# Finer output groups with a separate weighted buffer in the closing norm, and a reordered attention schedule on TensorE and VectorE

A Trainium2 kernel in raw Bass, reviewed for correctness before it was run.

## The reference

~~~python
import math
import jax
import jax.numpy as jnp
from jax import lax
import numpy as np
D_MODEL = 1024
BATCH = 1
SEQ = 512
DEPTH = 1
HEAD_DIM = 64
DIL_CONFIGS = ((128, 1), (512, 4), (2048, 16))
N_DIL_GROUPS = 3
DIL_HEADS = 4
DIL_WIDTH = DIL_HEADS * HEAD_DIM
MOBA_HEADS = 8
MOBA_WIDTH = MOBA_HEADS * HEAD_DIM
MOBA_BLOCK = 256
MOBA_TOPK = 3
MOBA_QCHUNK = 16
RMS_EPS = 1e-6
NEG_INF = -1e30
SPLIT_SIZES = (N_DIL_GROUPS * 3 * DIL_WIDTH, DIL_WIDTH, 3 * MOBA_WIDTH, MOBA_WIDTH, D_MODEL, D_MODEL)
IN_COLS = N_DIL_GROUPS * 3 * DIL_WIDTH + DIL_WIDTH + 4 * MOBA_WIDTH + 2 * D_MODEL
kernel_name = 'hybrid_dilated_moba_gated'
def alibi_slopes(n):
    return jnp.asarray(2.0 ** (-8.0 * np.arange(1, n + 1) / n), dtype=jnp.float32)
def rmsnorm(x, g):
    xf = x.astype(jnp.float32)
    y = xf * lax.rsqrt(jnp.mean(xf * xf, axis=-1, keepdims=True) + RMS_EPS)
    return (y * g.astype(jnp.float32)).astype(x.dtype)
def dilated_band_attention(q, k, v, window, dilation, slopes):
    B, S, H, Dh = q.shape
    d = dilation
    blk = window // dilation
    L = S // d
    nb = -(-L // blk)
    lp = nb * blk
    def to_res(t):
        t = t.astype(jnp.float32).reshape(B, L, d, H, Dh).transpose(0, 3, 2, 1, 4)
        t = jnp.pad(t, ((0, 0), (0, 0), (0, 0), (0, lp - L), (0, 0)))
        return t.reshape(B, H, d, nb, blk, Dh)
    def with_prev(t):
        prev = jnp.pad(t[:, :, :, :-1], ((0, 0), (0, 0), (0, 0), (1, 0), (0, 0), (0, 0)))
        return jnp.concatenate([prev, t], axis=4)
    qb = to_res(q)
    kk = with_prev(to_res(k))
    vv = with_prev(to_res(v))
    s = jnp.einsum('bhrnqd,bhrnkd->bhrnqk', qb, kk) * (Dh ** -0.5)
    qi = jnp.arange(blk)[:, None]
    kj = jnp.arange(2 * blk)[None, :]
    rel = blk + qi - kj
    blk_id = jnp.arange(nb)[:, None, None]
    valid = (rel >= 0) & (rel <= blk) & ((blk_id > 0) | (kj >= blk))
    bias = -slopes[:, None, None] * (rel * d).astype(jnp.float32)
    s = jnp.where(valid[None, None, None], s + bias[None, :, None, None], NEG_INF)
    m = jnp.max(s, axis=-1, keepdims=True)
    p = jnp.exp(s - m)
    den = jnp.sum(p, axis=-1)
    o = jnp.einsum('bhrnqk,bhrnkd->bhrnqd', p, vv) / den[..., None]
    lse = m[..., 0] + jnp.log(den)
    o = o.reshape(B, H, d, lp, Dh)[:, :, :, :L].transpose(0, 3, 2, 1, 4).reshape(B, S, H, Dh)
    lse = lse.reshape(B, H, d, lp)[:, :, :, :L].transpose(0, 3, 2, 1).reshape(B, S, H)
    return o, lse
def moba_attention(q, k, v, slopes):
    B, S, H, Dh = q.shape
    blk = MOBA_BLOCK
    nb = -(-S // blk)
    sp = nb * blk
    qc = MOBA_QCHUNK
    nch = sp // qc
    topk = min(MOBA_TOPK, nb)
    scale = Dh ** -0.5
    def prep(t):
        t = jnp.pad(t.astype(jnp.float32), ((0, 0), (0, sp - S), (0, 0), (0, 0)))
        return t.transpose(0, 2, 1, 3)
    qp, kp, vp = prep(q), prep(k), prep(v)
    kb = kp.reshape(B, H, nb, blk, Dh)
    vb = vp.reshape(B, H, nb, blk, Dh)
    kmean = jnp.mean(kb, axis=3)
    gate = jnp.einsum('bhtd,bhnd->bhtn', qp, kmean)
    qblk = jnp.arange(sp) // blk
    past = jnp.arange(nb)[None, :] < qblk[:, None]
    gate = jnp.where(past, gate, NEG_INF)
    _, sel = lax.top_k(gate, topk)
    sel_ok = sel < qblk[None, None, :, None]
    def chunks(t):
        return jnp.moveaxis(t.reshape(B, H, nch, qc, *t.shape[3:]), 2, 0)
    bidx = jnp.arange(B)[:, None, None, None]
    hidx = jnp.arange(H)[None, :, None, None]
    m = slopes[None, :, None, None]
    koff = jnp.arange(blk)
    def one_chunk(args):
        q_c, sel_c, ok_c, ci = args
        t_pos = ci * qc + jnp.arange(qc)
        c = (ci * qc) // blk
        k_sel = kb[bidx, hidx, sel_c]
        v_sel = vb[bidx, hidx, sel_c]
        s_pos = sel_c[..., None] * blk + koff
        d_sel = (t_pos[:, None, None] - s_pos).astype(jnp.float32)
        s_sel = jnp.einsum('bhqd,bhqnkd->bhqnk', q_c, k_sel) * scale - m[..., None] * d_sel
        s_sel = jnp.where(ok_c[..., None], s_sel, NEG_INF)
        k_own = lax.dynamic_index_in_dim(kb, c, axis=2, keepdims=False)
        v_own = lax.dynamic_index_in_dim(vb, c, axis=2, keepdims=False)
        d_own = t_pos[:, None] - (c * blk + koff)[None, :]
        s_own = jnp.einsum('bhqd,bhkd->bhqk', q_c, k_own) * scale - m * d_own.astype(jnp.float32)
        s_own = jnp.where(d_own >= 0, s_own, NEG_INF)
        s_all = jnp.concatenate([s_sel.reshape(B, H, qc, topk * blk), s_own], axis=-1)
        p = jax.nn.softmax(s_all, axis=-1)
        p_sel = p[..., :topk * blk].reshape(B, H, qc, topk, blk)
        p_own = p[..., topk * blk:]
        return (jnp.einsum('bhqnk,bhqnkd->bhqd', p_sel, v_sel)
                + jnp.einsum('bhqk,bhkd->bhqd', p_own, v_own))
    out = lax.map(one_chunk, (chunks(qp), chunks(sel), chunks(sel_ok), jnp.arange(nch)))
    out = jnp.moveaxis(out, 0, 2).reshape(B, H, sp, Dh)[:, :, :S]
    return out.transpose(0, 2, 1, 3)
def hybrid_layer(x, norm_g, w_in, b_merge, w_pa, w_pb, w_out):
    B, S, _ = x.shape
    h = rmsnorm(x, norm_g)
    proj = jnp.einsum('bsd,dc->bsc', h, w_in)
    offs = [int(o) for o in np.cumsum(SPLIT_SIZES)[:-1]]
    a_qkv, z_a, b_qkv, z_b, r_a, r_b = jnp.split(proj, offs, axis=-1)
    a_qkv = a_qkv.reshape(B, S, N_DIL_GROUPS, 3, DIL_HEADS, HEAD_DIM)
    slopes_a = alibi_slopes(N_DIL_GROUPS * DIL_HEADS).reshape(N_DIL_GROUPS, DIL_HEADS)
    outs, lses = [], []
    for g, (window, dilation) in enumerate(DIL_CONFIGS):
        o, lse = dilated_band_attention(a_qkv[:, :, g, 0], a_qkv[:, :, g, 1], a_qkv[:, :, g, 2],
                                        window, dilation, slopes_a[g])
        outs.append(o)
        lses.append(lse)
    wts = jax.nn.softmax(jnp.stack(lses, axis=0), axis=0)
    attn_a = jnp.sum(wts[..., None] * jnp.stack(outs, axis=0), axis=0).reshape(B, S, DIL_WIDTH)
    y_a = jnp.einsum('bsc,cd->bsd', attn_a.astype(x.dtype) * jax.nn.silu(z_a), w_pa)
    b_qkv = b_qkv.reshape(B, S, 3, MOBA_HEADS, HEAD_DIM)
    attn_b = moba_attention(b_qkv[:, :, 0], b_qkv[:, :, 1], b_qkv[:, :, 2],
                            alibi_slopes(MOBA_HEADS)).reshape(B, S, MOBA_WIDTH)
    y_b = jnp.einsum('bsc,cd->bsd', attn_b.astype(x.dtype) * jax.nn.silu(z_b), w_pb)
    merged = (jax.nn.sigmoid(r_a + b_merge[:D_MODEL]) * y_a
              + jax.nn.sigmoid(r_b + b_merge[D_MODEL:]) * y_b)
    return x + jnp.einsum('bsd,de->bse', merged, w_out)
def setup_inputs(seed: int = 0) -> dict:
    key = jax.random.key(seed)
    ks = jax.random.split(key, 8)
    x = jax.random.normal(ks[0], (BATCH, SEQ, D_MODEL), jnp.float32)
    norm_g = 1.0 + 0.05 * jax.random.normal(ks[1], (DEPTH, D_MODEL), jnp.float32)
    w_in = jax.random.normal(ks[2], (DEPTH, D_MODEL, IN_COLS), jnp.float32) * D_MODEL ** -0.5
    b_merge = 0.1 * jax.random.normal(ks[3], (DEPTH, 2 * D_MODEL), jnp.float32)
    w_pa = jax.random.normal(ks[4], (DEPTH, DIL_WIDTH, D_MODEL), jnp.float32) * DIL_WIDTH ** -0.5
    w_pb = jax.random.normal(ks[5], (DEPTH, MOBA_WIDTH, D_MODEL), jnp.float32) * MOBA_WIDTH ** -0.5
    w_out = jax.random.normal(ks[6], (DEPTH, D_MODEL, D_MODEL), jnp.float32) * D_MODEL ** -0.5
    final_g = 1.0 + 0.05 * jax.random.normal(ks[7], (D_MODEL,), jnp.float32)
    return {'x': x, 'norm_g': norm_g, 'w_in': w_in, 'b_merge': b_merge,
            'w_pa': w_pa, 'w_pb': w_pb, 'w_out': w_out, 'final_g': final_g}
def reference(x, norm_g, w_in, b_merge, w_pa, w_pb, w_out, final_g):
    for layer in range(DEPTH):
        x = hybrid_layer(x, norm_g[layer], w_in[layer], b_merge[layer],
                         w_pa[layer], w_pb[layer], w_out[layer])
    return rmsnorm(x, final_g)
_drawn_inputs = setup_inputs
def setup_inputs(seed=0):
    import zlib
    import numpy as np
    out = dict(_drawn_inputs(seed))
    spreads = {}
    factors = {'norm_g': 3.942, 'b_merge': 8.0}
    for name, (base, spread) in spreads.items():
        noise = np.random.default_rng([zlib.crc32(name.encode()), seed]).standard_normal(out[name].shape)
        drawn = base * np.exp(spread * noise) if base else spread * noise
        out[name] = jnp.asarray(drawn.astype(out[name].dtype))
    for name, factor in factors.items():
        out[name] = (out[name] * factor).astype(out[name].dtype)
    return out
~~~

## The kernel before

This version passed the check below.

Parts that the change does not touch are left out, as marked.

~~~python
from contextlib import ExitStack
import concourse.bass as bass
from concourse import mybir
import numpy as np
F32 = mybir.dt.float32
F32R = mybir.dt.float32r
I32 = mybir.dt.int32
ALU = mybir.AluOpType
ACT = mybir.ActivationFunctionType
AX = mybir.AxisListType
P = 128
SEQ = 512
D = 1024
TT = SEQ // P
KT_D = D // P
HD = 64
HU = 4
UW = HU * HD
EPS = 1e-6
BIG = 1e32
BAND, QUAD, HEX, FULL = range(4)
UNITS = [BAND, QUAD, HEX, FULL, FULL]
STACKED = (BAND, FULL)
NU = len(UNITS)
NH = NU * HU
NDIL = 3
DIL = [1, 4, 16]
C_A = NDIL * 3 * UW
C_ZA = C_A
C_B = C_ZA + UW
C_ZB = C_B + 3 * 2 * UW
C_RA = C_ZB + 2 * UW
C_RB = C_RA + D
def slopes(n):
    return [float(np.float32(2.0 ** (-8.0 * (i + 1) / n))) for i in range(n)]
SLOPE = slopes(NDIL * HU) + slopes(2 * HU)
CHUNKS = []
# ... lines 38 to 44 left out
ND = D // P
for j in range(ND // 2):
    CHUNKS += [("ra", C_RA + 256 * j), ("rb", C_RB + 256 * j), ("y", 256 * j)]
NS = 2 * len(CHUNKS)
OUT_AT = len(CHUNKS) - 3
LOADS = [("w", c) for c in range(OUT_AT)] + [("out", 0), ("out", 1)] + \
        [("w", c) for c in range(OUT_AT, len(CHUNKS))] + [("out", 2), ("out", 3)]
NRAW = 3
WARM = 14
NRING = 4
LOAD_OF = {item: n for n, item in enumerate(LOADS)}
def step_kind(n):
    return CHUNKS[n // 2][0]
def unit_step(u, kind, j):
# ... lines 59 to 63 left out
def pbank(n):
    return n % 2
def stacks(n):
    return n < 6 * NU and step_kind(n) in "kq" and UNITS[n // 6] in STACKED
def last_user(n):
# ... lines 69 to 90 left out
def blocks(kind):
    out = []
    for i, (at, n) in enumerate(prow(kind)):
        for b in range(n // P):
            kt = b if kind == FULL else (i - n // P + 1 + b if kind == BAND else i)
            out.append((i, kt, at + P * b))
    return out
def minima(kind):
    if kind == FULL:
        return [(i, 1, i) for i in range(TT)]
    if kind == BAND:
        return [(0, 1, 0), (1, 1, 0), (2, 2, 1)]
    return [(0, TT, 0)]
class Head:
    pass
HEADS = []
_s = _m = _t = 0
for h in range(NH):
    x = Head()
    x.n, x.unit, x.kind = h, h // HU, UNITS[h // HU]
    x.local, x.pair, x.part = h % HU, (h % HU) // 2, HD * (h % 2)
    x.fills, x.rows, x.blocks, x.minima = fills(x.kind), prow(x.kind), blocks(x.kind), minima(x.kind)
    x.s0, x.m0, x.t0 = _s, _m, _t
    x.tfills = -(-len(x.blocks) // 4)
    _s, _m, _t = _s + len(x.fills), _m + len(x.minima), _t + x.tfills
    HEADS.append(x)
def scores_slot(h):
    return 6 * (h // HU + 1) + h % HU
SCORES = {scores_slot(h): h for h in range(NH)}
TURNS = {scores_slot(h) + 1: h for h in range(NH)}
VALUES = {scores_slot(h) + 2: h for h in range(NH)}
MISC = []
COEF = scores_slot(NDIL * HU - 1) + 3
# ... lines 124 to 126 left out
GATED_A = {NZ0 + 2: 0, NZ0 + 3: 1}
GATED_B = {NZ0 + 3 + c: c for c in range(4)}
GATED = [("a", 0), ("a", 1), ("b", 0), ("b", 1), ("b", 2), ("b", 3)]
assert COEF + 7 < NZ0 + 2
def gated_in(slot):
    return [n for n, (w, c) in enumerate(GATED)
            if (GATED_A if w == "a" else GATED_B).get(slot) == c]
def hybrid_layer_program(nc, x, norm_g, w_in, b_merge, w_pa, w_pb, w_out, final_g, out):
    stats_dram = nc.dram_tensor("stats_by_position", (SEQ, NDIL * 8), F32, kind="Internal").ap()
    top = ExitStack()
    with top:
        def sb(name, shape, dt, stack=top):
            return stack.enter_context(nc.sbuf_tensor(name, shape, dt))
        def sem(name):
            return top.enter_context(nc.semaphore(name))
        raw = sb("raw", [P, NRAW, 2048], F32)
        w_hi = sb("w_hi", [P, NRING, 1024], F32R)
        w_lo = sb("w_lo", [P, NRING, 1024], F32R)
        gat_hi = sb("gat_hi", [P, 6, SEQ], F32R)
        gat_lo = sb("gat_lo", [P, 6, SEQ], F32R)
        d_quad = sb("d_quad", [P, P], F32)
        d_hex = sb("d_hex", [P, P], F32)
        ident = sb("ident", [P, P], F32)
        vecs = sb("vecs", [24, P], F32)
        gb = sb("gb", [P, 24], F32)
        hbias = sb("hbias", [P, 16], F32)
        ss = sb("ss", [P, 16], F32)
        unread = sb("unread", [P, 1], F32)
        var = sb("var", [P, TT], F32)
        rvar = sb("rvar", [P, TT], F32)
        mean0 = sb("mean0", [P, TT], F32)
        rms = sb("rms", [P, TT], F32)
        rstd = sb("rstd", [P, 8], F32)
        dstack = ExitStack()
        d_full = sb("d_full", [P, 512], F32, dstack)
        d_band = sb("d_band", [P, 512], F32, dstack)
        dstack.close()
        fg = sb("fg", [P, D], F32)
        hstack = ExitStack()
        hT_hi = sb("hT_hi", [P, KT_D, SEQ], F32R, hstack)
        hT_lo = sb("hT_lo", [P, KT_D, SEQ], F32R, hstack)
        xstack = ExitStack()
        xs = sb("xs", [P, TT, D], F32, xstack)
        squares = sb("squares", [P, TT, D], F32, xstack)
        xstack.close()
        astack = ExitStack()
        probs = sb("probs", [P, 2, 1280], F32, astack)
        fstack = ExitStack()
        KTf = sb("KTf", [P, 2, 4 * SEQ], F32, fstack)
        QTf = sb("QTf", [P, 2, 2 * SEQ], F32, fstack)
        fstack.close()
        KTs = sb("KTs", [P, HU, 2, SEQ], F32R, astack)
        QTs = sb("QTs", [P, HU, SEQ], F32R, astack)
        Vs = sb("Vs", [P, 2, TT, UW], F32, astack)
        probsT = sb("probsT", [P, 1280], F32, astack)
        o_dil = sb("o_dil", [P, NDIL, TT, UW], F32, astack)
        o_full = sb("o_full", [P, TT, 2 * UW], F32, astack)
        zf = sb("zf", [P, 6, SEQ], F32, astack)
        dil_T = sb("dil_T", [P, 2, SEQ], F32, astack)
        stats = sb("stats", [P, TT, NDIL * 8], F32, astack)
        stats3 = sb("stats3", [P, NDIL * TT, NDIL, 8], F32, astack)
# ... lines 188 to 190 left out
        gsum = sb("gsum", [P, NDIL * TT, NDIL, HU], F32, astack)
        gtot = sb("gtot", [P, NDIL * TT, HU], F32, astack)
        grec = sb("grec", [P, NDIL * TT, HU], F32, astack)
        coef = sb("coef", [P, NDIL * TT, HU], F32, astack)
        fmin = sb("fmin", [P, 2 * HU, TT], F32, astack)
        fsum = sb("fsum", [P, 2 * HU, TT], F32, astack)
        frec = sb("frec", [P, 2 * HU, TT], F32, astack)
        astack.close()
        hstack.close()
        wo_b_hi = sb("wo_b_hi", [P, 3, D], F32R)
        wo_b_lo = sb("wo_b_lo", [P, 3, D], F32R)
        res = sb("res", [P, 2, D], F32)
        gate = sb("gate", [P, 4, SEQ], F32)
        wo_a_hi = sb("wo_a_hi", [P, 5, D], F32R)
        wo_a_lo = sb("wo_a_lo", [P, 5, D], F32R)
        mrg_hi = sb("mrg_hi", [P, ND, SEQ], F32R)
        mrg_lo = sb("mrg_lo", [P, ND, SEQ], F32R)
        ysum = sb("ysum", [P, 2, SEQ], F32)
        ps = top.enter_context(nc.psum_tensor("ps", [P, 8, 512], F32))
        def ybank(n):
            return SB if ysteps(n) % 2 == 0 else TB
        SB, TB, PVB, MB = 2, 4, 6, 7
        OUT_BANKS = [6, 7, 0, 1, 2, 3, 4, 5]
        x_in = [sem(f"x_in{i}") for i in range(TT)]
        vec_in = sem("vec_in")
        fg_in = sem("fg_in")
        raw_in = [sem(f"raw_in{i}") for i in range(NRAW)]
        first_half_in = [sem(f"first_half_in{i}") for i in range(2)]
        const_step = sem("const_step")
        consts_ready = sem("consts_ready")
        squared = sem("squared")
        act_chain = sem("act_chain")
        dve_chain = sem("dve_chain")
        var_ready = sem("var_ready")
        rstd_ready = sem("rstd_ready")
# ... lines 226 to 257 left out
        gated_hi = sem("gated_hi")
        gated_lo = sem("gated_lo")
        y_taken = sem("y_taken")
        merged = sem("merged")
        mrg_hi_ready = sem("mrg_hi_ready")
        mrg_lo_ready = sem("mrg_lo_ready")
        out_ready = sem("out_ready")
        res_in = [sem(f"res_in{i}") for i in range(2)]
        res_added = sem("res_added")
        res_squared = sem("res_squared")
        out_rms = sem("out_rms")
        out_done = sem("out_done")
        out_mean0 = sem("out_mean0")
        stored = [sem(f"stored{i}") for i in range(2)]
        w_in_t = w_in.rearrange("(k p) c -> p k c", p=P)
        w_pa_t = w_pa.rearrange("(k p) c -> p k c", p=P)
        w_pb_t = w_pb.rearrange("(k p) c -> p k c", p=P)
        w_out_t = w_out.rearrange("(k p) c -> p k c", p=P)
        x_t = x.rearrange("b (n p) d -> p (b n) d", p=P)
        out_t = out.rearrange("b (n p) d -> p (b n) d", p=P)
        def raw_waits(item, half=0):
            if item == ("w", 0):
                return first_half_in[half], 16
            n = LOAD_OF[item]
            count = 0
            for m in range(n % NRAW, n + 1, NRAW):
                k, c = LOADS[m]
                count += 0 if m == 0 else 32 if k == "w" and CHUNKS[c][0] == "y" else 16
            return raw_in[n % NRAW], count
        def halves_before(n):
            return (2 * sum(1 for k, _ in LOADS[:n + 1] if k == "w"),
                    2 * sum(1 for k, _ in LOADS[:n + 1] if k == "out"))
        def raw_half(n):
            slot = LOAD_OF[("w", n // 2)] % NRAW
            kt = 6 if step_kind(n) == "y" else KT_D
            return raw[:, slot, 0:kt * 256].rearrange("p (k c) -> p k c", k=kt)[:, :, P * (n % 2):P * (n % 2) + P], kt
        def ring(t, n, kt):
            return t[:, n % NRING, 0:kt * P].rearrange("p (k c) -> p k c", k=kt)
        def raw_out(k):
            return raw[:, LOAD_OF[("out", k // 2)] % NRAW, D * (k % 2):D * (k % 2) + D]
        def wo(part, k):
            a, b = (wo_a_hi, wo_b_hi) if part == "hi" else (wo_a_lo, wo_b_lo)
            return a[:, k, :] if k < 5 else b[:, k - 5, :]
# ... lines 301 to 334 left out
        def _(sp):
            for i in range(TT):
                sp.dma_start(xs[:, i, :], x_t[:, i, :]).then_inc(x_in[i], 16)
            for n, (k, c) in enumerate(LOADS):
                if n >= NRAW:
                    ring_n, out_n = halves_before(n - NRAW)
                    sp.wait_ge(hi_ready, ring_n)
                    sp.wait_ge(lo_ready, ring_n)
                    if out_n:
                        sp.wait_ge(wo_hi_ready, out_n)
                        sp.wait_ge(wo_lo_ready, out_n)
                slot, s = raw[:, n % NRAW, :], raw_in[n % NRAW]
                if k == "out":
                    sp.dma_start(slot.rearrange("p (k c) -> p k c", k=2), w_out_t[:, 2 * c:2 * c + 2, :]).then_inc(s, 16)
                elif CHUNKS[c][0] == "y":
                    at = CHUNKS[c][1]
                    dst = slot[:, 0:6 * 256].rearrange("p (k c) -> p k c", k=6)
                    sp.dma_start(dst[:, 0:2, :], w_pa_t[:, :, at:at + 256]).then_inc(s, 16)
                    sp.dma_start(dst[:, 2:6, :], w_pb_t[:, :, at:at + 256]).then_inc(s, 16)
                else:
                    at = CHUNKS[c][1]
                    dst = slot.rearrange("p (k c) -> p k c", k=KT_D)
                    if n == 0:
                        sp.dma_start(dst[:, :, 0:P], w_in_t[:, :, at:at + P]).then_inc(first_half_in[0], 16)
                        sp.dma_start(dst[:, :, P:256], w_in_t[:, :, at + P:at + 256]).then_inc(first_half_in[1], 16)
                    else:
                        sp.dma_start(dst, w_in_t[:, :, at:at + 256]).then_inc(s, 16)
            sp.wait_ge(masked, _s)
            sp.dma_start(fg[:, :], final_g.partition_broadcast(P)).then_inc(fg_in, 16)
            sp.wait_ge(projected, NS - 2)
            for i in range(2):
                sp.dma_start(res[:, i, :], x_t[:, i, :]).then_inc(res_in[i], 16)
            for i in range(TT):
                for e in range(2):
                    half = slice(512 * e, 512 * e + 512)
                    sp.wait_ge(out_done, 2 * i + e + 1)
                    sp.dma_start(out_t[:, i, half], res[:, i % 2, half]).then_inc(stored[i % 2], 16)
                if i + 2 < TT:
                    sp.wait_ge(stored[i % 2], 32)
                    sp.dma_start(res[:, i % 2, :], x_t[:, i + 2, :]).then_inc(res_in[i % 2], 16)
            for i in range(2):
                sp.wait_ge(stored[i], 64)
        @block.gpsimd
        def _(pool):
            steps = [0]
            def link(ins):
                ins.then_inc(const_step, 1)
                steps[0] += 1
                pool.wait_ge(const_step, steps[0])
            link(nc.gpsimd.memset(ident[:], 0.0))
            nc.gpsimd.affine_select(out=ident[:], in_=ident[:], compare_op=ALU.not_equal, fill=1.0, base=0,
                                    pattern=[[-1, P]], channel_multiplier=1).then_inc(consts_ready, 1)
            pool.wait_ge(consts_ready, 1)
            def lows(n):
# ... lines 389 to 394 left out
                nc.gpsimd.tensor_tensor(ring(w_lo, n, kt), src, ring(w_hi, n, kt).bitcast(F32),
                                        ALU.subtract).then_inc(lo_ready, 1)
            link(nc.gpsimd.iota(d_full[:], [[-1, 512]], base=384, channel_multiplier=1,
                                allow_small_or_imprecise_dtypes=True))
            link(nc.gpsimd.affine_select(out=d_full[:], in_=d_full[:], compare_op=ALU.is_ge, fill=BIG, base=384,
                                         pattern=[[-1, 512]], channel_multiplier=1))
            band = d_band[:].rearrange("p (a c) -> p a c", a=2)
            link(nc.gpsimd.iota(band, [[0, 2], [-1, 256]], base=P, channel_multiplier=1,
                                allow_small_or_imprecise_dtypes=True))
            link(nc.gpsimd.affine_select(out=band, in_=band, compare_op=ALU.is_ge, fill=BIG, base=P,
                                         pattern=[[0, 2], [-1, 256]], channel_multiplier=1))
            link(nc.gpsimd.affine_select(out=band, in_=band, compare_op=ALU.is_ge, fill=BIG, base=0,
# ... lines 407 to 421 left out
        def _(pe):
# ... lines 423 to 425 left out
            for i in range(TT):
# ... lines 427 to 432 left out
                if i == TT - 2:
                    pe.wait_ge(vec_in, 32)
                    pe.transpose(ps[:, 7, SEQ - 24:SEQ], vecs[:, :], ident[0:24, 0:24]).then_inc(vecs_turned, 1)
            def weights_wait(n):
                pe.wait_ge(hi_ready, n + 1)
# ... lines 438 to 514 left out
            def scores(h, f):
# ... lines 516 to 525 left out
                for i, at, k0, nk in h.fills[f][2]:
# ... lines 527 to 532 left out
                    else:
                        K, Q = (t[h.part:h.part + HD, h.pair, 0:SEQ] for t in (KTf, QTf))
                        last = pe.matmul(bank[:, at:at + nk], Q[:, rows], K[:, k0:k0 + nk], start=True, stop=True)
                last.then_inc(scored, 1)
            def turns(h, f):
                for f in [f]:
                    if h.t0 + f >= 2:
                        turn_taken_wait(pe, h.t0 + f - 2)
                    for b, (i, _, at) in enumerate(h.blocks[4 * f:4 * f + 4]):
                        pe.wait_ge(exp_ready, TT * h.n + i + 1)
                        last = pe.transpose(ps[:, TB + (h.t0 + f) % 2, P * b:P * b + P],
                                            probs[:, h.n % 2, at:at + P], ident[:, :])
                    last.then_inc(turned, 1)
            def values(h):
# ... lines 547 to 552 left out
                for i in range(TT):
                    mine = [(b, kt) for b, (q, kt, _) in enumerate(h.blocks) if q == i]
                    for b, kt in mine:
                        last = pe.matmul(ps[:, PVB, HD * i:HD * i + HD], probsT[:, P * b:P * b + P],
                                         Vs[:, h.unit % 2, kt, HD * h.local:HD * h.local + HD],
                                         start=((b, kt) == mine[0]), stop=((b, kt) == mine[-1]))
                last.then_inc(valued, 1)
            for s in range(NS):
                score, turn = [], []
                if s in SCORES:
                    h = HEADS[SCORES[s]]
                    score = [lambda h=h, f=f: scores(h, f) for f in range(len(h.fills))]
                if s in TURNS:
                    h = HEADS[TURNS[s]]
                    turn = [lambda h=h, f=f: turns(h, f) for f in range(h.tfills)]
                between = score[:2]
                if s in VALUES:
                    between.append(lambda: values(HEADS[VALUES[s]]))
                between += score[2:3] + turn[:1] + score[3:] + turn[1:]
                for m, (slot, what, at) in enumerate(MISC):
                    if slot == s:
                        between.append(lambda m=m, what=what, at=at: turn_misc(m, what, at))
                pieces = step_pieces(s)
                n, m = len(pieces), len(between)
                for i, piece in enumerate(pieces):
                    piece()
                    for other in between[m * i // n:m * (i + 1) // n]:
                        other()
            for i in range(TT):
                banks = [OUT_BANKS[2 * i], OUT_BANKS[2 * i + 1]]
                if 2 in banks or 4 in banks:
                    pe.wait_ge(y_taken, ysteps(NS) - (4 in banks) * (ybank(NS - 1) != 4))
                if 0 in banks:
                    proj_taken_wait(pe, NS - 3)
                    proj_taken_wait(pe, NS - 4)
                if MB in banks:
                    pe.wait_ge(misc_taken, len(MISC))
                    pe.wait_ge(values_taken, NH)
                order = [(k, e) for k in range(KT_D) for e in range(2)] if i == 0 else \
                        [(k, e) for e in range(2) for k in range(KT_D)]
                for k, e in order:
                    if i == 0 and e == 0:
                        pe.wait_ge(wo_lo_ready, k + 1)
                        pe.wait_ge(wo_hi_ready, k + 1)
                        pe.wait_ge(mrg_hi_ready, k + 1)
                        pe.wait_ge(mrg_lo_ready, k + 1)
                    o, cols = ps[:, banks[e], :], slice(512 * e, 512 * e + 512)
                    mh, ml = mrg_hi[:, k, P * i:P * i + P], mrg_lo[:, k, P * i:P * i + P]
                    pe.matmul(o, mh, wo("hi", k)[:, cols], start=(k == 0), stop=False)
                    pe.matmul(o, mh, wo("lo", k)[:, cols], start=False, stop=False)
                    last = pe.matmul(o, ml, wo("hi", k)[:, cols], start=False, stop=(k == KT_D - 1))
                    if k == KT_D - 1:
                        last.then_inc(out_ready, 1)
        @block.scalar
        def _(act):
            def highs(n):
                s, count = raw_waits(("w", n // 2), n % 2)
                act.wait_ge(s, count)
                if n == 2:
# ... lines 612 to 629 left out
            for i in range(TT):
                act.wait_ge(x_in[i], 16)
                nc.scalar.activation(squares[:, i, :], xs[:, i, :], ACT.Square,
                                     accum_out=ss[:, i:i + 1]).then_inc(squared, 1)
                act.wait_ge(var_ready, i + 1)
                nc.scalar.activation(rstd[:, i:i + 1], rvar[:, i:i + 1], ACT.Sqrt).then_inc(rstd_ready, 1)
            highs(0)
            act.wait_ge(x_turned, TT)
            act.wait_ge(gb_ready, 1)
            for k in range(KT_D):
                nc.scalar.activation(hT_hi[:, k, :], ps[:, k, :], ACT.Copy,
                                     scale=gb[:, k:k + 1]).then_inc(hT_hi_ready, 1)
            def take_step(n):
                kind = step_kind(n)
                u, j = n // 6, n % 2
                src = ps[:, pbank(n), :]
                if kind in ("q", "v") or (kind == "k" and UNITS[u] in STACKED):
# ... lines 647 to 649 left out
                    if kind in "kq" and UNITS[u] in STACKED:
                        for e in range(2):
                            same, _ = halves(e)
                            dst = KTs[same, 2 * j + e, 0, :] if kind == "k" else QTs[same, 2 * j + e, :]
                            nc.scalar.activation(dst, src[same, :], ACT.Copy,
                                                 scale=HD ** -0.5 if kind == "q" else 1.0).then_inc(split_hi, 1)
                    elif kind == "q":
                        nc.scalar.activation(residue_major(UNITS[u], QTf[:, j, 0:SEQ]),
                                             residue_order(UNITS[u], src), ACT.Copy,
                                             scale=HD ** -0.5).then_inc(proj_taken[pbank(n)], 1)
                    else:
                        if u >= 2:
# ... lines 662 to 664 left out
                elif kind == "z":
                    act.wait_ge(projected, n + 1)
                    nc.scalar.activation(zf[:, n - NZ0, :], src, ACT.Tanh, scale=0.5).then_inc(z_tanh, 1)
                elif kind in ("ra", "rb"):
                    act.wait_ge(projected, n + 1)
# ... lines 670 to 675 left out
                    nc.scalar.activation(gate[:, 2 * b + j, :], src, ACT.Tanh, scale=0.5,
                                         bias=hbias[:, 8 * b + c:8 * b + c + 1]).then_inc(proj_taken[pbank(n)], 1)
            def take_turns(h):
                for f in range(h.tfills):
                    if (h.t0 + f) % 2 == 0:
# ... lines 681 to 684 left out
                        nc.scalar.copy(probsT[:, 512 * f:512 * f + n],
                                       ps[:, TB, 0:n]).then_inc(turn_taken[0], 1)
            def exps(h):
                for i, (at, n) in enumerate(h.rows):
# ... lines 689 to 691 left out
                    nc.scalar.activation(row, row, ACT.Exp, bias=nmin(h, i), scale=-1.0,
                                         accum_out=psum_den(h, i)).then_inc(exp_ready, 1)
            def by_position(g):
                if DIL[g] == 1:
# ... lines 696 to 698 left out
            def store_stats(g):
                act.wait_ge(exp_ready, TT * HU * (g + 1))
                for view, part in by_position(g):
                    act.dma_start(view[:, :, 8 * g:8 * g + 8], stats[part, :, 8 * g:8 * g + 8]).then_inc(stats_out, 16)
                    n_out[0] += 1
            def load_stats():
# ... lines 705 to 737 left out
                if s in TURNS:
                    take_turns(HEADS[TURNS[s]])
                for g in range(NDIL):
                    if s == scores_slot(HU * g + 3) + 1:
                        store_stats(g)
                if s == COEF - 1:
                    load_stats()
                if s == COEF:
                    act.wait_ge(gdif_ready, 1)
                    nc.scalar.activation(gexp[:], gdif[:], ACT.Exp).then_inc(gexp_ready, 1)
            merged_high(NS - 1)
            for i in range(TT):
                for e in range(2):
                    act.wait_ge(res_added, 2 * i + e + 1)
                    nc.scalar.activation(ps[:, OUT_BANKS[2 * i + e], :], res[:, i % 2, 512 * e:512 * e + 512],
                                         ACT.Square, accum_out=ss[:, 4 + 2 * i + e:5 + 2 * i + e]).then_inc(res_squared, 1)
                act.wait_ge(out_mean0, i + 1)
                act.wait_ge(res_squared, 2 * i + 2)
                nc.scalar.activation(rms[:, i:i + 1], ss[:, 5 + 2 * i:6 + 2 * i], ACT.Sqrt, scale=1.0 / D,
                                     bias=mean0[:, i:i + 1]).then_inc(out_rms, 1)
        @block.vector
        def _(dve):
            chain = [0]
            def link(ins):
                ins.then_inc(dve_chain, 1)
                chain[0] += 1
                dve.wait_ge(dve_chain, chain[0])
            def scale_rows(i):
                dve.wait_ge(rstd_ready, i + 1)
                nc.vector.tensor_scalar(xs[:, i, :], xs[:, i, :], rstd[:, i:i + 1], None,
                                        ALU.mult).then_inc(x_scaled, 1)
            for i in range(TT):
                dve.wait_ge(squared, i + 1)
                link(nc.vector.tensor_scalar(var[:, i:i + 1], ss[:, i:i + 1], 1.0 / D, EPS, ALU.mult, ALU.add))
                nc.vector.reciprocal(rvar[:, i:i + 1], var[:, i:i + 1]).then_inc(var_ready, 1)
                scale_rows(i)
            dve.wait_ge(vecs_turned, 1)
            link(nc.vector.tensor_copy(gb[:], ps[:, 7, SEQ - 24:SEQ]))
            nc.vector.tensor_scalar(hbias[:], gb[:, 8:24], 0.5, None, ALU.mult).then_inc(gb_ready, 1)
            dve.wait_ge(hi_ready, 1)
            src, kt = raw_half(0)
            nc.vector.tensor_tensor(ring(w_lo, 0, kt), src, ring(w_hi, 0, kt).bitcast(F32),
                                    ALU.subtract).then_inc(lo_ready, 1)
            for k in range(KT_D):
                dve.wait_ge(hT_hi_ready, k + 1)
                nc.vector.scalar_tensor_tensor(out=hT_lo[:, k, :], in0=ps[:, k, :], scalar=gb[:, k:k + 1],
                                               in1=hT_hi[:, k, :].bitcast(F32), op0=ALU.mult,
                                               op1=ALU.subtract).then_inc(hT_lo_ready, 1)
            def wo_lows(k):
# ... lines 787 to 789 left out
            def stack_parts(n):
                src = ps[:, pbank(n), :]
                for e in range(2):
# ... lines 793 to 799 left out
                    else:
                        k = KTs[:, 2 * (n % 2) + e, :, :]
                        nc.vector.tensor_tensor(k[same, 1, :], src[same, :], k[same, 0, :].bitcast(F32),
                                                ALU.subtract).then_inc(k_low, 1)
            def copy_parts(n):
                for e in range(2):
                    same, other = halves(e)
# ... lines 807 to 809 left out
            def take_step(n):
# ... lines 811 to 813 left out
                elif kind == "k":
                    dve.wait_ge(projected, n + 1)
                    dve.wait_ge(scored, before_in_place(n))
                    nc.vector.tensor_copy(residue_major(UNITS[u], KTf[:, j, 0:SEQ]),
                                          residue_order(UNITS[u], ps[:, pbank(n), :])).then_inc(proj_taken[pbank(n)], 1)
                elif kind == "z":
                    z = zf[:, n - NZ0, :]
                    dve.wait_ge(z_tanh, n - NZ0 + 1)
                    nc.vector.scalar_tensor_tensor(out=z, in0=z, scalar=1.0, in1=ps[:, pbank(n), :],
                                                   op0=ALU.add, op1=ALU.mult).then_inc(proj_taken[pbank(n)], 1)
            def take_misc(m, what, at):
                dve.wait_ge(misc_ready, m + 1)
                src = ps[:, MB, :]
                if what == "a":
# ... lines 828 to 831 left out
                    else:
                        dve.wait_ge(misc_taken, m)
                        acc = residue_order(g, acc)
                        nc.vector.tensor_tensor(acc, residue_major(g, src), acc, ALU.add).then_inc(misc_taken, 1)
                else:
                    z = zf[:, 2 + at, :]
                    proj_taken_wait(dve, NZ0 + 2 + at)
                    nc.vector.tensor_tensor(z, src, z, ALU.mult).then_inc(misc_taken, 1)
            def gate_dilated(c):
                n = GATED.index(("a", c))
                m = [w == "a" and at == (c, NDIL - 1) for _, w, at in MISC].index(True)
                dve.wait_ge(misc_taken, m + 1)
                proj_taken_wait(dve, NZ0 + c)
                nc.vector.tensor_tensor(zf[:, c, :], dil_T[:, c, :], zf[:, c, :], ALU.mult).then_inc(dil_gated, 1)
            def gated_lows(n):
                w, c = GATED[n]
# ... lines 848 to 851 left out
            def take_turns(h):
                for f in range(h.tfills):
                    if (h.t0 + f) % 2 == 1:
# ... lines 855 to 858 left out
                        nc.vector.tensor_copy(probsT[:, 512 * f:512 * f + n],
                                              ps[:, TB + 1, 0:n]).then_inc(turn_taken[1], 1)
            def mask_fill(h, f):
                lo, hi, _ = h.fills[f]
# ... lines 863 to 894 left out
            def take_values(h):
# ... lines 896 to 900 left out
                else:
# ... lines 902 to 904 left out
                    nc.vector.tensor_tensor(o_full[:, :, HD * n:HD * n + HD], src,
                                            frec[:, n, :].unsqueeze(2).broadcast_to([P, TT, HD]),
                                            ALU.mult).then_inc(values_taken, 1)
            def coef_begin():
                dve.wait_ge(stats_in, 16 * NDIL)
# ... lines 910 to 924 left out
            def scale_group(g):
# ... lines 926 to 928 left out
                nc.vector.tensor_tensor(o, o, c.unsqueeze(2).broadcast_to([P, TT * HU, HD]),
                                        ALU.mult).then_inc(o_scaled, 1)
            def merge(n):
                d, j = ysteps(n), n % 2
# ... lines 933 to 937 left out
                link(nc.vector.scalar_tensor_tensor(out=ysum[:, 0, :] if d % 2 == 0 else ysum[:, 1, :],
                                                    in0=gate[:, j, :], scalar=1.0, in1=ps[:, ybank(n), :],
                                                    op0=ALU.add, op1=ALU.mult))
                g = gate[:, 2 + j, :]
                nc.vector.scalar_tensor_tensor(out=g, in0=g, scalar=1.0, in1=ps[:, ybank(n) + 1, :], op0=ALU.add,
                                               op1=ALU.mult).then_inc(y_taken, 1)
                dve.wait_ge(y_taken, d + 1)
                acc = ysum[:, d % 2, :]
                nc.vector.tensor_tensor(acc, acc, g, ALU.add).then_inc(merged, 1)
                dve.wait_ge(mrg_hi_ready, d + 1)
                nc.vector.tensor_tensor(mrg_lo[:, d, :], acc, mrg_hi[:, d, :].bitcast(F32),
                                        ALU.subtract).then_inc(mrg_lo_ready, 1)
            dve.wait_ge(consts_ready, 2)
            apart = d_hex[:].bitcast(I32)
            link(nc.vector.tensor_scalar(apart, apart, 3, None, ALU.bitwise_and))
            link(nc.vector.tensor_scalar(d_hex[:], apart, 1.0, BIG, ALU.min, ALU.mult))
            link(nc.vector.tensor_tensor(d_hex[:], d_hex[:], d_quad[:], ALU.max))
            for s in range(NS):
                if s:
                    take_step(s - 1)
                if s and step_kind(s - 1) == "y":
                    merge(s - 1)
                if s == 2 * OUT_AT - 3:
                    for k in range(4):
                        wo_lows(k)
                if s >= NS - 2:
                    for k in (4, 5) if s == NS - 2 else (6, 7):
                        wo_lows(k)
                if s in SCORES:
                    softmax_in(HEADS[SCORES[s]])
                if s and stacks(s - 1) and step_kind(s - 1) == "k":
                    copy_parts(s - 1)
                if s in VALUES:
                    take_values(HEADS[VALUES[s]])
                if s in TURNS:
                    take_turns(HEADS[TURNS[s]])
                for m, (slot, what, at) in enumerate(MISC):
                    if slot == s:
                        take_misc(m, what, at)
                if s == COEF:
                    coef_begin()
                if s == COEF + 1:
                    coef_end()
                if COEF < s <= COEF + NDIL:
                    scale_group(s - COEF - 1)
                if s in GATED_A:
                    gate_dilated(GATED_A[s])
                for n in gated_in(s - 1):
                    gated_lows(n)
            merge(NS - 1)
            dve.wait_ge(fg_in, 16)
            for i in range(TT):
                dve.wait_ge(res_in[i % 2], 16 * (i // 2 + 1))
                r = res[:, i % 2, :]
                for e in range(2):
                    half = r[:, 512 * e:512 * e + 512]
                    dve.wait_ge(out_ready, 2 * i + e + 1)
                    nc.vector.scalar_tensor_tensor(out=half, in0=ps[:, OUT_BANKS[2 * i + e], :], scalar=0.25,
                                                   in1=half, op0=ALU.mult, op1=ALU.add).then_inc(res_added, 1)
                    if e == 0:
                        dve.wait_ge(res_squared, 2 * i + 1)
                        nc.vector.tensor_scalar(mean0[:, i:i + 1], ss[:, 4 + 2 * i:5 + 2 * i], 1.0 / D, EPS,
                                                ALU.mult, ALU.add).then_inc(out_mean0, 1)
                dve.wait_ge(out_rms, i + 1)
                link(nc.vector.reciprocal(rstd[:, 4 + i:5 + i], rms[:, i:i + 1]))
                for e in range(2):
                    half = r[:, 512 * e:512 * e + 512]
                    nc.vector.scalar_tensor_tensor(out=half, in0=half, scalar=rstd[:, 4 + i:5 + i],
                                                   in1=fg[:, 512 * e:512 * e + 512], op0=ALU.mult,
                                                   op1=ALU.mult).then_inc(out_done, 1)
_INS = ["x", "norm_g", "w_in", "b_merge", "w_pa", "w_pb", "w_out", "final_g"]
_FLAT = {"w_in", "w_pa", "w_pb", "w_out"}
def kernel(**inputs):
    import concourse.bacc as bacc
    from concourse.bass_utils import run_bass_kernel_spmd
    nc = bacc.Bacc("TRN2", target_bir_lowering=False, num_devices=1)
    arrays, args = {}, []
    for name in _INS:
        a = np.ascontiguousarray(inputs[name])
        if name in _FLAT:
            a = a.reshape(a.shape[1:])
        arrays[f"in_{name}"] = a
        args.append(nc.dram_tensor(f"in_{name}", a.shape, mybir.dt.from_np(a.dtype), kind="ExternalInput").ap())
    out = nc.dram_tensor("out_0", (1, SEQ, D), F32, kind="ExternalOutput").ap()
# ... lines 1022 to 1025 left out
~~~

## The change

The output projection is cut into nine column groups, the last half-tile becoming two quarters, so that less work remains after the final matmul. Multiplication by `final_g` moves ahead of the reciprocal RMS into a `weighted` buffer that takes over the space of `gate`. `res` can then be reloaded without waiting for the stores. In the attention phase, transposes, merge transposes and key copies are reordered to give the engines steadier work.

~~~diff
--- before.py
+++ after.py
@@ -100,8 +100,12 @@
         return [(i, 1, i) for i in range(TT)]
     if kind == BAND:
         return [(0, 1, 0), (1, 1, 0), (2, 2, 1)]
     return [(0, TT, 0)]
+GROUPS = [(i, 512 * e, 512) for i in range(TT) for e in range(2)]
+GROUPS[-1:] = [(TT - 1, 512, 256), (TT - 1, 768, 256)]
+def groups_of(i):
+    return [g for g, (tile, _, _) in enumerate(GROUPS) if tile == i]
 class Head:
     pass
 HEADS = []
 _s = _m = _t = 0
@@ -149,15 +153,16 @@
         ident = sb("ident", [P, P], F32)
         vecs = sb("vecs", [24, P], F32)
         gb = sb("gb", [P, 24], F32)
         hbias = sb("hbias", [P, 16], F32)
-        ss = sb("ss", [P, 16], F32)
+        ss = sb("ss", [P, TT], F32)
+        out_ss = sb("out_ss", [P, len(GROUPS)], F32)
         unread = sb("unread", [P, 1], F32)
         var = sb("var", [P, TT], F32)
         rvar = sb("rvar", [P, TT], F32)
-        mean0 = sb("mean0", [P, TT], F32)
+        mean = sb("mean", [P, len(GROUPS)], F32)
         rms = sb("rms", [P, TT], F32)
-        rstd = sb("rstd", [P, 8], F32)
+        rstd = sb("rstd", [P, 2 * TT], F32)
         dstack = ExitStack()
         d_full = sb("d_full", [P, 512], F32, dstack)
         d_band = sb("d_band", [P, 512], F32, dstack)
         dstack.close()
@@ -199,9 +204,12 @@
         hstack.close()
         wo_b_hi = sb("wo_b_hi", [P, 3, D], F32R)
         wo_b_lo = sb("wo_b_lo", [P, 3, D], F32R)
         res = sb("res", [P, 2, D], F32)
-        gate = sb("gate", [P, 4, SEQ], F32)
+        wstack = ExitStack()
+        gate = sb("gate", [P, 4, SEQ], F32, wstack)
+        wstack.close()
+        weighted = sb("weighted", [P, 2, D], F32)
         wo_a_hi = sb("wo_a_hi", [P, 5, D], F32R)
         wo_a_lo = sb("wo_a_lo", [P, 5, D], F32R)
         mrg_hi = sb("mrg_hi", [P, ND, SEQ], F32R)
         mrg_lo = sb("mrg_lo", [P, ND, SEQ], F32R)
@@ -209,9 +217,9 @@
         ps = top.enter_context(nc.psum_tensor("ps", [P, 8, 512], F32))
         def ybank(n):
             return SB if ysteps(n) % 2 == 0 else TB
         SB, TB, PVB, MB = 2, 4, 6, 7
-        OUT_BANKS = [6, 7, 0, 1, 2, 3, 4, 5]
+        OUT_BANKS = [6, 7, 0, 1, 2, 3, 4, 5, 6]
         x_in = [sem(f"x_in{i}") for i in range(TT)]
         vec_in = sem("vec_in")
         fg_in = sem("fg_in")
         raw_in = [sem(f"raw_in{i}") for i in range(NRAW)]
@@ -266,9 +274,10 @@
         res_added = sem("res_added")
         res_squared = sem("res_squared")
         out_rms = sem("out_rms")
         out_done = sem("out_done")
-        out_mean0 = sem("out_mean0")
+        out_mean = sem("out_mean")
+        weighed = sem("weighed")
         stored = [sem(f"stored{i}") for i in range(2)]
         w_in_t = w_in.rearrange("(k p) c -> p k c", p=P)
         w_pa_t = w_pa.rearrange("(k p) c -> p k c", p=P)
         w_pb_t = w_pb.rearrange("(k p) c -> p k c", p=P)
@@ -364,17 +373,18 @@
             sp.wait_ge(projected, NS - 2)
             for i in range(2):
                 sp.dma_start(res[:, i, :], x_t[:, i, :]).then_inc(res_in[i], 16)
             for i in range(TT):
-                for e in range(2):
-                    half = slice(512 * e, 512 * e + 512)
-                    sp.wait_ge(out_done, 2 * i + e + 1)
-                    sp.dma_start(out_t[:, i, half], res[:, i % 2, half]).then_inc(stored[i % 2], 16)
+                for g in groups_of(i):
+                    cols = slice(GROUPS[g][1], GROUPS[g][1] + GROUPS[g][2])
+                    sp.wait_ge(out_done, g + 1)
+                    sp.dma_start(out_t[:, i, cols], weighted[:, i % 2, cols]).then_inc(stored[i % 2], 16)
                 if i + 2 < TT:
-                    sp.wait_ge(stored[i % 2], 32)
+                    sp.wait_ge(res_squared, groups_of(i)[-1] + 1)
+                    sp.wait_ge(weighed, groups_of(i)[-1] + 1)
                     sp.dma_start(res[:, i % 2, :], x_t[:, i + 2, :]).then_inc(res_in[i % 2], 16)
-            for i in range(2):
-                sp.wait_ge(stored[i], 64)
+            for b in range(2):
+                sp.wait_ge(stored[b], 16 * sum(1 for tile, _, _ in GROUPS if tile % 2 == b))
         @block.gpsimd
         def _(pool):
             steps = [0]
             def link(ins):
@@ -567,37 +577,42 @@
                     turn = [lambda h=h, f=f: turns(h, f) for f in range(h.tfills)]
                 between = score[:2]
                 if s in VALUES:
                     between.append(lambda: values(HEADS[VALUES[s]]))
-                between += score[2:3] + turn[:1] + score[3:] + turn[1:]
+                between += score[2:] + turn[:2]
                 for m, (slot, what, at) in enumerate(MISC):
                     if slot == s:
                         between.append(lambda m=m, what=what, at=at: turn_misc(m, what, at))
+                between += turn[2:]
                 pieces = step_pieces(s)
                 n, m = len(pieces), len(between)
                 for i, piece in enumerate(pieces):
                     piece()
                     for other in between[m * i // n:m * (i + 1) // n]:
                         other()
             for i in range(TT):
-                banks = [OUT_BANKS[2 * i], OUT_BANKS[2 * i + 1]]
+                groups = groups_of(i)
+                banks = [OUT_BANKS[g] for g in groups]
                 if 2 in banks or 4 in banks:
                     pe.wait_ge(y_taken, ysteps(NS) - (4 in banks) * (ybank(NS - 1) != 4))
                 if 0 in banks:
                     proj_taken_wait(pe, NS - 3)
                     proj_taken_wait(pe, NS - 4)
                 if MB in banks:
                     pe.wait_ge(misc_taken, len(MISC))
                     pe.wait_ge(values_taken, NH)
-                order = [(k, e) for k in range(KT_D) for e in range(2)] if i == 0 else \
-                        [(k, e) for e in range(2) for k in range(KT_D)]
-                for k, e in order:
-                    if i == 0 and e == 0:
+                order = [(k, g) for k in range(KT_D) for g in groups] if i == 0 else \
+                        [(k, g) for g in groups for k in range(KT_D)]
+                for k, g in order:
+                    if g == 0:
                         pe.wait_ge(wo_lo_ready, k + 1)
                         pe.wait_ge(wo_hi_ready, k + 1)
                         pe.wait_ge(mrg_hi_ready, k + 1)
                         pe.wait_ge(mrg_lo_ready, k + 1)
-                    o, cols = ps[:, banks[e], :], slice(512 * e, 512 * e + 512)
+                    if g == len(GROUPS) - 1 and k == 0:
+                        pe.wait_ge(res_squared, 1)
+                    _, at, n = GROUPS[g]
+                    o, cols = ps[:, OUT_BANKS[g], 0:n], slice(at, at + n)
                     mh, ml = mrg_hi[:, k, P * i:P * i + P], mrg_lo[:, k, P * i:P * i + P]
                     pe.matmul(o, mh, wo("hi", k)[:, cols], start=(k == 0), stop=False)
                     pe.matmul(o, mh, wo("lo", k)[:, cols], start=False, stop=False)
                     last = pe.matmul(o, ml, wo("hi", k)[:, cols], start=False, stop=(k == KT_D - 1))
@@ -746,16 +761,17 @@
                     act.wait_ge(gdif_ready, 1)
                     nc.scalar.activation(gexp[:], gdif[:], ACT.Exp).then_inc(gexp_ready, 1)
             merged_high(NS - 1)
             for i in range(TT):
-                for e in range(2):
-                    act.wait_ge(res_added, 2 * i + e + 1)
-                    nc.scalar.activation(ps[:, OUT_BANKS[2 * i + e], :], res[:, i % 2, 512 * e:512 * e + 512],
-                                         ACT.Square, accum_out=ss[:, 4 + 2 * i + e:5 + 2 * i + e]).then_inc(res_squared, 1)
-                act.wait_ge(out_mean0, i + 1)
-                act.wait_ge(res_squared, 2 * i + 2)
-                nc.scalar.activation(rms[:, i:i + 1], ss[:, 5 + 2 * i:6 + 2 * i], ACT.Sqrt, scale=1.0 / D,
-                                     bias=mean0[:, i:i + 1]).then_inc(out_rms, 1)
+                for g in groups_of(i):
+                    _, at, n = GROUPS[g]
+                    act.wait_ge(res_added, g + 1)
+                    nc.scalar.activation(ps[:, OUT_BANKS[g], 0:n], res[:, i % 2, at:at + n],
+                                         ACT.Square, accum_out=out_ss[:, g:g + 1]).then_inc(res_squared, 1)
+                act.wait_ge(out_mean, groups_of(i)[-1] - i)
+                act.wait_ge(res_squared, groups_of(i)[-1] + 1)
+                nc.scalar.activation(rms[:, i:i + 1], out_ss[:, g:g + 1], ACT.Sqrt, scale=1.0 / D,
+                                     bias=mean[:, g - 1:g]).then_inc(out_rms, 1)
         @block.vector
         def _(dve):
             chain = [0]
             def link(ins):
@@ -964,14 +980,14 @@
                     for k in (4, 5) if s == NS - 2 else (6, 7):
                         wo_lows(k)
                 if s in SCORES:
                     softmax_in(HEADS[SCORES[s]])
-                if s and stacks(s - 1) and step_kind(s - 1) == "k":
-                    copy_parts(s - 1)
                 if s in VALUES:
                     take_values(HEADS[VALUES[s]])
                 if s in TURNS:
                     take_turns(HEADS[TURNS[s]])
+                if s and stacks(s - 1) and step_kind(s - 1) == "k":
+                    copy_parts(s - 1)
                 for m, (slot, what, at) in enumerate(MISC):
                     if slot == s:
                         take_misc(m, what, at)
                 if s == COEF:
@@ -987,25 +1003,38 @@
             merge(NS - 1)
             dve.wait_ge(fg_in, 16)
             for i in range(TT):
                 dve.wait_ge(res_in[i % 2], 16 * (i // 2 + 1))
-                r = res[:, i % 2, :]
-                for e in range(2):
-                    half = r[:, 512 * e:512 * e + 512]
-                    dve.wait_ge(out_ready, 2 * i + e + 1)
-                    nc.vector.scalar_tensor_tensor(out=half, in0=ps[:, OUT_BANKS[2 * i + e], :], scalar=0.25,
-                                                   in1=half, op0=ALU.mult, op1=ALU.add).then_inc(res_added, 1)
-                    if e == 0:
-                        dve.wait_ge(res_squared, 2 * i + 1)
-                        nc.vector.tensor_scalar(mean0[:, i:i + 1], ss[:, 4 + 2 * i:5 + 2 * i], 1.0 / D, EPS,
-                                                ALU.mult, ALU.add).then_inc(out_mean0, 1)
+                groups = groups_of(i)
+                for g in groups:
+                    _, at, n = GROUPS[g]
+                    part, cols = res[:, i % 2, at:at + n], slice(at, at + n)
+                    dve.wait_ge(out_ready, g + 1)
+                    nc.vector.scalar_tensor_tensor(out=part, in0=ps[:, OUT_BANKS[g], 0:n], scalar=0.25,
+                                                   in1=part, op0=ALU.mult, op1=ALU.add).then_inc(res_added, 1)
+                    dve.wait_ge(res_added, g + 1)
+                    if g == groups[0] and i >= 2:
+                        dve.wait_ge(stored[i % 2], 16 * len(groups_of(i - 2)))
+                    nc.vector.tensor_tensor(weighted[:, i % 2, cols], part, fg[:, cols],
+                                            ALU.mult).then_inc(weighed, 1)
+                    if g != groups[-1]:
+                        dve.wait_ge(res_squared, g + 1)
+                        if g == groups[0]:
+                            nc.vector.tensor_scalar(mean[:, g:g + 1], out_ss[:, g:g + 1], 1.0 / D, EPS,
+                                                    ALU.mult, ALU.add).then_inc(out_mean, 1)
+                        else:
+                            dve.wait_ge(out_mean, g - i)
+                            nc.vector.scalar_tensor_tensor(out=mean[:, g:g + 1], in0=out_ss[:, g:g + 1],
+                                                           scalar=1.0 / D, in1=mean[:, g - 1:g], op0=ALU.mult,
+                                                           op1=ALU.add).then_inc(out_mean, 1)
                 dve.wait_ge(out_rms, i + 1)
-                link(nc.vector.reciprocal(rstd[:, 4 + i:5 + i], rms[:, i:i + 1]))
-                for e in range(2):
-                    half = r[:, 512 * e:512 * e + 512]
-                    nc.vector.scalar_tensor_tensor(out=half, in0=half, scalar=rstd[:, 4 + i:5 + i],
-                                                   in1=fg[:, 512 * e:512 * e + 512], op0=ALU.mult,
-                                                   op1=ALU.mult).then_inc(out_done, 1)
+                link(nc.vector.reciprocal(rstd[:, TT + i:TT + i + 1], rms[:, i:i + 1]))
+                dve.wait_ge(weighed, groups[-1] + 1)
+                for g in groups:
+                    _, at, n = GROUPS[g]
+                    cols = weighted[:, i % 2, at:at + n]
+                    nc.vector.tensor_scalar(cols, cols, rstd[:, TT + i:TT + i + 1], None,
+                                            ALU.mult).then_inc(out_done, 1)
 _INS = ["x", "norm_g", "w_in", "b_merge", "w_pa", "w_pb", "w_out", "final_g"]
 _FLAT = {"w_in", "w_pa", "w_pb", "w_out"}
 def kernel(**inputs):
     import concourse.bacc as bacc
~~~

## The check

The check is the build for the chip, then a run in the instruction-level simulator with its race detector on. The run must end, and the outputs must be finite and agree with the reference within bounds. The ways it can end:

A. it passes
B. a data race: two accesses to the same memory (SBUF, PSUM or DRAM) that nothing orders, a PSUM bank conflict among them
C. a semaphore race: a wait that different increments can meet, or an increment or clear that is not ordered with a wait and can change what the wait sees
D. deadlock or hang: instructions wait on each other for ever, whether the build finds the cycle, the simulator stops, or the run times out
E. NaN or inf turns up in an output or on the way
F. wrong values: finite, but they differ from the reference by more than the check allows
G. a read of memory that was never written or still holds another tile's data, or an access out of bounds
H. the build refuses the kernel: no space, an operand or instruction that the hardware rules do not allow, or a check of the builder such as low-precision accumulation
I. the chip stops the program with an error

## The review, before the run

**Output groups.** `GROUPS` has nine entries. `groups_of` gives [0,1], [2,3], [4,5] and [6,7,8], with banks 6,7 / 0,1 / 2,3 / 4,5,6.

**Bank 6, used twice.** Group 8 overwrites the bank that held group 0.
- DVE reads group 0 and raises `res_added` to 1. ACT waits for that, writes its squares into bank 6 and raises `res_squared` to 1.
- PE waits with `pe.wait_ge(res_squared, 1)` at `g == len(GROUPS) - 1 and k == 0`, before the `start=True` matmul. Both earlier accesses are ordered.
- The first use still waits for `values_taken` and `misc_taken`, because bank 7 is in the same tile.
- Group 8 fills, reads and squares only `0:256`, so nothing unwritten is read.

**`weighted` over `gate`.** Both take 8 KiB per partition at one address.
- The last `merge` waits on its linked read and on `y_taken`. It then waits for `mrg_hi_ready`, which ACT can raise only after `merged`. Every `gate` access is therefore over before the first `weighted` write.
- For tiles 2 and 3, DVE waits for `stored[i % 2]` at `16 * len(groups_of(i - 2))` = 32, which is both stores of the earlier tile.
- A later store on that semaphore needs a later `out_done`, so no other increment can meet the wait.
- The closing waits are 64 and 80, for four and five stores.

**`res` reload.** SP waits for `res_squared` and `weighed` at 2, then 4. That covers ACT's read and DVE's last read. The stores no longer read `res`.

**`out_mean` counts.** Increments per tile are 1, 1, 1, 2.
- ACT waits for `groups_of(i)[-1] - i` = 1, 2, 3, 5, which matches.
- For group 7, DVE waits for `g - i` = 4, which is exactly the increment of group 6.
- Sqrt takes `out_ss[:, g]` with bias `mean[:, g-1]`. On tile 3 that is column 7, already holding groups 6 and 7 plus EPS.

**Same-engine hazards on DVE.** The in-place add is awaited through `res_added`, the product through `weighed`, and the reciprocal through `link`. ACT's Square and DVE's product both only read `res`.

**Tail deadlock.** DVE waits for `res_squared` g+1 only after giving `res_added` g+1. SP issues tile 0's stores and its reload before waiting on tile 1. No cycle is found.

**Reordered attention.** This deserves the least trust, because several wait lines are not shown.
- PE now issues the merge transposes before `turn[2:]`, while DVE still runs `take_turns` before `take_misc`.
- A cycle would need two merge transposes in one slot whose third turn fill DVE takes. The second transpose would wait for `take_misc`, which sits behind that fill.
- The visible sizes give COEF = 24. With `NZ0` = 30, the six "a" items fit one per slot at 26 to 31, consistent with `assert COEF + 7 < NZ0 + 2`. The "b" items fit at 33 to 36.
- One item per slot depends only on DVE work of earlier slots or on `take_values`, which precedes `take_turns`. That closes the suspicion.
- The full heads have `t0` = 16, 19, 22 and so on, so even heads give the third fill to ACT. ACT does not hold back the merge transpose either.
- Placing all scores before the turns is safe. Masking head h needs only the turns of head h-2, from an earlier slot.

**`copy_parts` moved after `take_turns`.** It already followed `softmax_in`, and values and turns do not read `KTs`. The scores that need the copied keys come in later slots. `link` counts in program order, and the move leaves its numbers as they were.

**Space and types.** The small tensors grow by tens of bytes. The attention layout comes to roughly 206 KiB of the usable 208 KiB, on an estimate of the hidden tensors, so it should still fit. The 256-column matmuls and stores are ordinary shapes. `ss` needs only four columns for the first norm.

**Numerics.** `(res*fg)*rstd` replaces `(res*rstd)*fg`, a rounding difference only.

Chances: A 85%, B 4%, C 2%, D 4%, E 0.5%, F 1.5%, G 1%, H 1.5%, I 0.5%.

Forecast: A.

## The result

The version passed the check.

## An earlier try

An earlier version of this change failed with a data race:

~~~text
PsumBankConflict: PSUM bank conflict (core 0): PE WRITE(ps) and the earlier Activation WRITE(ps) both use PSUM bank 6, partitions 0-31, and nothing orders them: the earlier instruction is Activation instruction #268 and engine PE is only synchronized with Activation instructions through #267. Two engines may not access one 2048-byte PSUM bank within the same 32-partition quadrant at the same time, reads included and whether or not their bytes overlap (here partitions 0-127 on Activation and 0-127 on PE): the bank is one single-ported RAM per partition and the hardware does not arbitrate. On trn2 the NEFF runs to completion and NRT reports TRAINIUM_NC_ERROR_TYPE_PSUM_COLLISION (NRT_EXEC_COMPLETED_WITH_ERR, code 1004), a colliding read can return corrupted data and a colliding Activation or DVE write is mostly dropped; measured for every pairing of a PE write, an Activation read or write and a DVE read or write in one block, clean across quadrants and across banks. Order the two with a semaphore wait, or put them on different banks. (neuron-cc's scheduler fences such pairs, in a pass concourse does not run; Tile serializes the accesses to each PSUM bank.)
[cut]
~~~

From that version to this one:

~~~diff
--- before.py
+++ after.py
@@ -603,19 +603,19 @@
                 order = [(k, g) for k in range(KT_D) for g in groups] if i == 0 else \
                         [(k, g) for g in groups for k in range(KT_D)]
                 for k, g in order:
                     if g == 0:
                         pe.wait_ge(wo_lo_ready, k + 1)
                         pe.wait_ge(wo_hi_ready, k + 1)
                         pe.wait_ge(mrg_hi_ready, k + 1)
                         pe.wait_ge(mrg_lo_ready, k + 1)
                     if g == len(GROUPS) - 1 and k == 0:
-                        pe.wait_ge(res_added, 1)
+                        pe.wait_ge(res_squared, 1)
                     _, at, n = GROUPS[g]
                     o, cols = ps[:, OUT_BANKS[g], 0:n], slice(at, at + n)
                     mh, ml = mrg_hi[:, k, P * i:P * i + P], mrg_lo[:, k, P * i:P * i + P]
                     pe.matmul(o, mh, wo("hi", k)[:, cols], start=(k == 0), stop=False)
                     pe.matmul(o, mh, wo("lo", k)[:, cols], start=False, stop=False)
                     last = pe.matmul(o, ml, wo("hi", k)[:, cols], start=False, stop=(k == KT_D - 1))
                     if k == KT_D - 1:
                         last.then_inc(out_ready, 1)
         @block.scalar
~~~

## Why

The version passed, so the run ended, the detector reported nothing and the values agreed. The one place where an earlier try decides is the second use of PSUM bank 6.

**Bank 6.** `OUT_BANKS = [6, 7, 0, 1, 2, 3, 4, 5, 6]` gives groups 0 and 8 the same bank. Group 0's bank has three users in a row:
- PE fills it.
- DVE reads it in the add that raises `res_added`.
- ACT waits `act.wait_ge(res_added, g + 1)` and then writes its squares into `ps[:, OUT_BANKS[g], 0:n]`.

The last user is ACT, and its Square raises `res_squared` on completion. The passing line is `pe.wait_ge(res_squared, 1)`. It also covers DVE's read, because ACT waited for `res_added` first.

The earlier try had `pe.wait_ge(res_added, 1)`. One DVE increment then released both ACT's Square and PE's group 8 matmul, and nothing ordered these two. The tool reported just such a pair: "PE WRITE(ps) and the earlier Activation WRITE(ps) both use PSUM bank 6". Only that wait differs between the two versions. ACT's output is easy to overlook, since only its `accum_out` is used afterwards.

**`weighted`.** It has 2 × 1024 floats per partition, as `gate` had 4 × 512, and is declared after `wstack.close()`. The last `merge` reads `gate` in the add that raises `merged`. The first `weighted` write comes after `dve.wait_ge(out_ready, g + 1)`, which needs PE to have passed `pe.wait_ge(mrg_hi_ready, k + 1)` for all eight k. The body that raises `mrg_hi_ready` is left out above; the clean detector run supports that link.

For tiles 2 and 3, `dve.wait_ge(stored[i % 2], 16 * len(groups_of(i - 2)))` asks for 32, the full count of two stores. A wait for 16 could be met by increments from both stores before either had finished, as the DMA page of the Trainium skill explains (not run). The closing totals are 64 for four stores and 80 for five.

**`res`.** The reload waits for `res_squared` and `weighed` at 2, then at 4. Those are ACT's and DVE's last reads of tiles 0 and 1. They repeat an order that is already there: before the reload SP has waited for `out_done` of every group of that tile, and DVE raises it after its own waits for `weighed` and for `out_rms`, which ACT raises after waiting for `res_squared`.

**Mean columns.** DVE writes columns 0, 2, 4, 6 and 7 of `mean`. `bias=mean[:, g - 1:g]` reads 0, 2, 4 and 7. An index by tile would read column 1 on tile 1, which nothing writes (not run). `out_mean` rises to 1, 2, 3 and 5 by the end of each tile, and `groups_of(i)[-1] - i` gives the same numbers. Group 7 waits for 4, which is group 6's increment. EPS enters once per tile, in the first group.

**Numerics.** The product order changes from `rstd` first to `fg` first. The pass shows that the difference stays within the bounds.

**Attention order.** Several wait lines of the attention phase are left out. The pass shows that the new order of turns, merge transposes and `copy_parts` ends and is ordered. The text does not settle how much slack each wait has; the kernel before, with its older order, passed as well. Nor is any gain in speed shown.

## On a chip

No chip run is shown. The ScalarE page of the Trainium skill says that Sqrt comes from a table with a loose error budget, so whether the chip's values stay within the bounds, and how long the new schedule takes, remain open.

## The review in hindsight

The forecast was right. The deciding step was the walk through bank 6: "DVE reads group 0 and raises `res_added` to 1. ACT waits for that, writes its squares into bank 6 and raises `res_squared` to 1." It names the last user of the bank and the semaphore that user raises, then checks PE's wait against that one. The same walk would have condemned the earlier try, whose wait stopped one link short.

The counts for `stored`, `out_mean`, `weighed` and the `mean` columns were worked out with numbers and agree with the code.

One thing could be sharper. The review called the attention reorder the place of least trust, while the only failure on record sits in the bank reuse. It closed that reuse correctly but did not say that a wait on `res_added` in its place would have been a race.

## What to carry to other kernels

When a PSUM bank is given a second use, list every engine that touched it in the first use, including an engine that writes there only to have somewhere to put an unused result. Make the new writer wait on the semaphore of the last user, not on the one that released that user: that increment alone does not order the two engines it releases. Then check that the wait also covers every other engine on the list, as it does here because ACT had waited for DVE's read. The PSUM page of the Trainium skill says the hardware does not arbitrate such a pair, so the program has to order the two or put them on different banks or quadrants.
